# A change to a kernel

A Trainium2 kernel in raw Bass. Each change is traced through the code before it is run; then its result is given, and at the end why.

## The inputs

From the reference program:

~~~python
D_MODEL = 1024
BATCH = 1
SEQ = 256
DEPTH = 2
N_A_LAYERS = DEPTH // 2
N_B_LAYERS = DEPTH - N_A_LAYERS
PLE_DIM = 256
DN_ALPHA = (2.0 * DEPTH) ** 0.25
DN_BETA = (8.0 * DEPTH) ** -0.25
NORM_EPS = 1e-5
ML_HEADS = 8
ML_QK_DIM = D_MODEL // (2 * ML_HEADS)
ML_V_DIM = D_MODEL // ML_HEADS
ML_CHUNK = 64
ML_Q_END = ML_HEADS * ML_QK_DIM
ML_K_END = 2 * ML_HEADS * ML_QK_DIM
ML_V_END = ML_K_END + ML_HEADS * ML_V_DIM
ML_I_END = ML_V_END + ML_HEADS
ML_F_END = ML_I_END + ML_HEADS
ML_IN_COLS = ML_F_END + D_MODEL
MLA_HEADS = 8
MLA_NOPE_DIM = 128
MLA_ROPE_DIM = 64
MLA_V_DIM = 128
MLA_KV_RANK = 256
MLA_Q_RANK = 384
ROPE_THETA = 10000.0
ATTN_BLOCK = 128
PEER_HEADS = 8
PEER_N_KEYS = 128
PEER_N_EXPERTS = PEER_N_KEYS * PEER_N_KEYS
PEER_KEY_DIM = 256
PEER_HALF = PEER_KEY_DIM // 2
PEER_TOPK = 16
PEER_BLOCK = 128
DEPTH_2 = 1
HEAD_DIM = 64
NSA_HEADS = 8
NSA_KV_GROUPS = 2
NSA_REP = NSA_HEADS // NSA_KV_GROUPS
SB_HEADS = 8
CMP_BLOCK = 32
CMP_STRIDE = 16
def setup_inputs(seed=0):
    out = dict(first_inputs(seed))
    for name, value in second_inputs(seed + 1).items():
        if name != "x":
            out[name + "_2"] = value
    return out
def setup_inputs(seed=0):
    import zlib
    import numpy as np
    out = dict(_drawn_inputs(seed))
    spreads = {}
    factors = {'a_hn_g': 3.9,
     'kv_norm_g': 7.589,
     'b_q_norm_g': 8.0,
     'cmp_pos_k_2': 194.782,
     'cmp_pos_v_2': 24.387}
    for name, (base, spread) in spreads.items():
        noise = np.random.default_rng([zlib.crc32(name.encode()), seed]).standard_normal(out[name].shape)
        drawn = base * np.exp(spread * noise) if base else spread * noise
        out[name] = __import__('jax').numpy.asarray(drawn.astype(out[name].dtype))
    for name, factor in factors.items():
        out[name] = (out[name] * factor).astype(out[name].dtype)
    return out
~~~

## The kernel

This version passes the check below. Parts that the changes do not touch are left out, as marked.

~~~python
import math
from contextlib import ExitStack
import numpy as np
import concourse.bass as bass
from concourse import mybir
F32 = mybir.dt.float32
U32 = mybir.dt.uint32
I32 = mybir.dt.int32
ALU = mybir.AluOpType
ACT = mybir.ActivationFunctionType
AX = mybir.AxisListType.X
P = 128
D = 1024
T = 256
TB = T // P
KC = D // P
# ... lines 17 to 20 left out
H = 8
# ... lines 22 to 42 left out
FC = FF // P
SCALE = 1.0 / math.sqrt(HD)
# ... lines 45 to 50 stand in the diff
    with ExitStack() as ctx:
        program(nc, a, out, ctx, dbg or {})
def program(nc, a, out, ctx, dbg):
    def sb(name, shape, dt=F32):
        return ctx.enter_context(nc.sbuf_tensor(name, shape, dt))
    sems = {}
    def sem(name):
        if name not in sems:
            sems[name] = ctx.enter_context(nc.semaphore(name))
        return sems[name]
    ring = sb("ring", [P, NW, SLOT])
    arena = sb("arena", [P, SLOTS * 2 * D])
    qreg = sb("qreg", [P, 4096])
    sreg = sb("sreg", [P, 4096])
    xt = sb("x_tok", [P, TB, D])
    yt = sb("y_tok", [P, TB, D])
    xT = sb("xT", [P, KC, T])
    lnp = sb("lnp", [P, 2, D])
    ident = sb("ident", [P, P])
    identa = sb("identa", [P, P])
    ones = sb("ones", [P, P])
    upper = sb("upper", [P, P])
    maskT = sb("maskT", [P, 384])
    maskS = sb("maskS", [P, 384])
    keep = sb("keep", [P, 384])
    maskQ = sb("maskQ", [P, 384])
    iota16 = sb("iota16", [P, 16])
    bnst = sb("bnst", [P, 2, 6])
    mv = sb("mv", [P, 2])
    var = sb("var", [P, 16])
    sdv = sb("sdv", [P, 16])
    rstd = sb("rstd", [P, 16])
    psum = [ctx.enter_context(nc.psum_tensor(f"bank{b}", [P, 512], F32)) for b in range(8)]
    def carve(region, parts=P):
        at = [0]
        def take(*shape, p=parts):
            n = int(np.prod(shape))
            v = region[0:p, at[0]:at[0] + n]
            at[0] += n
            assert at[0] <= region.shape[1], (at, region.shape)
            if len(shape) > 1:
                names = "abcd"[:len(shape)]
                v = v.rearrange(f"p ({' '.join(names)}) -> p {' '.join(names)}",
                                **{k: s for k, s in zip(names, shape)})
            return v
        return take
    bank_full = [sem(f"bank_full{b}") for b in range(8)]
    bank_free = [sem(f"bank_free{b}") for b in range(8)]
    slot_loaded = [sem(f"slot_loaded{i}") for i in range(NW)]
    place = {}
    uses = [0] * 8
    def full(eng, name):
        b, k = place[name]
        eng.wait_ge(bank_full[b], k + 1)
        return psum[b]
    def moved(eng, name):
        b, k = place[name]
# ... lines 108 to 113 stand in the diff
        def __init__(self, eng, name):
            self.eng, self.sem, self.n = eng, sem(name), 0
# ... lines 116 to 124 left out
    A = dict(qT=c(4, T), kT=c(4, T), v=c(TB, H, 129), og=c(TB, D), h=c(TB, H, 128),
             negM=c(H, 384), Pm=c(2, 384), tm=c(2, 384), hT=c(KC, T), g=c(D))
    c = carve(sreg)
    A.update(sel=c(H, P, p=8), ig=c(T, p=8), xf=c(T, p=8), ax=c(T, p=8), ex=c(T, p=8), lf=c(T, p=8),
             B=c(T, p=8), a=c(T, p=8), M=c(T, p=8), nM=c(T, p=8), m=c(T, p=8))
    c = carve(qreg)
    A.update(acol=c(TB, H), enm=c(TB, H), den=c(2, 2), rden=c(2, 2), st=c(TB * H, 6),
             mu=c(16), t1=c(16), t2=c(16), bif=c(2, p=8))
# ... lines 133 to 146 left out
    eidx = sb("eidx", [P, TB, PAIRS], U32)
    gate = sb("gate", [P, TB, PAIRS])
    gsum = sb("gsum", [P, UH])
    grec = sb("grec", [P, UH])
    idc = sb("idc", [P, SLOTS], U32)
    gcur = sb("gcur", [P, SLOTS])
    dots = sb("dots", [P, SLOTS])
    glu = sb("glu", [P, SLOTS])
# ... lines 155 to 157 left out
    M = dict(knT=c(H, T), v=c(TB, D), qnT=c(H, T), oT=c(H, T), krm=c(4, 2, T), ckvT=c(2, T),
             cqT=c(3, T), R=c(2, 2, T), K12=c(2, T), t=c(4, T))
    c = carve(sreg)
    M.update(E=c(3, 384), PT=c(4, 384), ckv=c(KV_RANK), ckv2=c(KV_RANK))
# ... lines 162 to 167 stand in the diff
    rsum = sb("rsum", [P, 3, 2])
    rrec = sb("rrec", [P, 3, 2])
    c = carve(arena)
    N = dict(qT=c(4, T), ksT=c(2, T), kwT=c(2, T), vs=c(TB, P), vw=c(TB, P), qbT=c(4, T), kbT=c(4, T),
             vb=c(TB, 512), sgm=c(16, T), oaT=c(4, T), obT=c(4, T), g1=c(D), g2=c(D), sbk=c(4, 384),
             sbp=c(2, 384))
    sbk, sbp = N["sbk"], N["sbp"]
    c = carve(qreg)
    N.update(E=c(3, 384), PT=c(4, 384), bh=c(2, 384), dist=c(384))
# ... lines 177 to 183 stand in the diff
    kcv = c(4, T)
    c = carve(arena[:, :])
    F = dict(hid=c(FC, T))
    NX = 8
    @block.tensor
    def _(pe):
        n_open = [0]
        held = set()
        def open_(name):
            b = n_open[0] % 8
            n_open[0] += 1
            k = uses[b]
            uses[b] += 1
            place[name] = (b, k)
            if k:
                pe.wait_ge(bank_free[b], k)
            return psum[b]
        def close(ins, name):
            ins.then_inc(bank_full[place[name][0]], 1)
        def mm(o, l, r, start=True, stop=True):
            return nc.tensor.matmul(o, l, r, start=start, stop=stop)
        nw = [0]
        def take(src, kc, n, p=P):
            i = nw[0]
            nw[0] += 1
            s = i % NW
            rec = dict(kind="w", src=src, slot=s, i=i, kc=kc, n=n, p=p, done=None)
            loads.append(rec)
            pe.wait_ge(slot_loaded[s], 16 * (i // NW + 1))
            v = ring[0:p, s, 0:kc * n].rearrange("p (k n) -> p k n", k=kc)
            return v, rec
# ... lines 215 to 220 stand in the diff
            return w[:, c0:c0 + n].rearrange("(k p) n -> p k n", p=P)
        def featT(name, w, src, cols, kc, rhs=None, m=P):
            o = open_(name)
            for k in range(kc):
                l = w[:, k, cols] if isinstance(cols, slice) else cols(k)
                ins = mm(o[0:m, 0:T], l, src[:, k, :], k == 0, k == kc - 1)
            close(ins, name)
        def tok(name, src, w, tb, n, kc, wk=0, cols=slice(None)):
            o = open_(name)
            for k in range(kc):
                ins = mm(o[:, 0:n], src[:, k, tb * P:(tb + 1) * P], w[:, k, cols], k == 0, k == kc - 1)
            close(ins, name)
        def transposes(name, src, dst_chunks, tbs, ready, base):
            for tb in tbs:
                pe.wait_ge(ready, base + tb + 1)
                for g0 in range(0, dst_chunks, 4):
                    g1 = min(g0 + 4, dst_chunks)
                    nm = f"{name}_{tb}_{g0 // 4}"
                    o = open_(nm)
                    for k in range(g0, g1):
                        ins = nc.tensor.transpose(o[:, (k - g0) * P:(k - g0 + 1) * P],
                                                  src[:, tb, k * P:(k + 1) * P], ident[:, :])
                    close(ins, nm)
        def await_T(name, chunks=KC):
# ... lines 245 to 256 stand in the diff
        w, rec = take(rows(win, A_G, 2 * H), KC, 2 * H)
        featT("gi", w, xT, slice(0, H), KC, m=H)
        featT("gf", w, xT, slice(H, 2 * H), KC, m=H)
# ... lines 260 to 265 stand in the diff
        pe.wait_ge(sem("gates"), 1)
        o = open_("acol")
        for tb in range(TB):
            nc.tensor.transpose(o[:, tb * H:tb * H + H], A["a"][:, tb * P:(tb + 1) * P], ident[0:H, 0:H])
            ins = nc.tensor.transpose(o[:, 16 + tb * H:16 + tb * H + H], A["m"][:, tb * P:(tb + 1) * P],
                                      ident[0:H, 0:H])
        close(ins, "acol")
        for j in range(4):
            o = open_(f"nb{j}")
            for e in range(2):
# ... lines 276 to 285 stand in the diff
                moved(pe, f"q{h // 2}")
                moved(pe, f"k{h // 2}")
            o = open_(f"mS{h}")
            mm(o[:, 0:T], A["kT"][r, h // 2, 0:P], A["qT"][r, h // 2, :])
            close(mm(o[:, T:384], A["kT"][r, h // 2, P:T], A["qT"][r, h // 2, P:T]), f"mS{h}")
        def mO(h):
            moved(pe, f"mS{h}")
            o = open_(f"mO{h}")
            pm = A["Pm"][:, h % 2, :]
            mm(o[:, 0:129], pm[:, 0:P], A["v"][:, 0, h, :])
            mm(o[:, 129:258], pm[:, P:T], A["v"][:, 0, h, :], True, False)
            close(mm(o[:, 129:258], pm[:, T:384], A["v"][:, 1, h, :], False, True), f"mO{h}")
        mS(0)
        mS(1)
        for tb in range(TB):
# ... lines 301 to 303 left out
        for h in range(H):
# ... lines 305 to 307 left out
            if h < 4:
                half, tb = h // TB, h % TB
                if tb == 0:
                    w, rec = take(rows(win, A_O + half * 512, 512), KC, 512)
# ... lines 312 to 321 stand in the diff
            def scores(tb, j):
# ... lines 323 to 326 left out
                o = open_(nm)
                for e in range(4):
                    ch = j * 4 + e
                    ins = mm(o[:, e * P:(e + 1) * P], pq[:, ch, tb * P:(tb + 1) * P], wk[:, 0, ch * P:(ch + 1) * P])
                close(ins, nm)
            for j in range(4):
                w, rec = take(rows(a["peer_w_q"][l], j * 512, 512), KC, 512)
                for e in range(4):
                    featT(f"pq{l}_{j * 4 + e}", w, xT, slice(e * P, (e + 1) * P), KC)
                last_use(rec, f"pq{l}_{j * 4 + 3}")
                if j == 0:
                    wk, rk = take(a["keysT"][l].unsqueeze(1), 1, 2048)
# ... lines 339 to 341 left out
            last_use(rk, f"sc{l}_1_3")
            aux(lnp[:, :, :], a["lnp"][l, 1], "lnp", (sem("x_ready"), TB * xv))
            for tb in range(TB):
                r = l * TB + tb
                nm = [f"pe{l}_{tb}_{half}" for half in range(2)]
                o = [open_(x) for x in nm]
                if r == 0:
                    pe.sem_inc(sem("row_free"), SLOTS)
                def body(it, first=False):
                    for s in range(SLOTS):
                        pe.wait_ge(sem("diag"), r * PAIRS + it * SLOTS + s + 1)
                        for half in range(2):
                            ins = mm(o[half][:, :], diag[:, s, :],
# ... lines 355 to 380 left out
        wd, rec = take(rows(a["kv_w_down_r"], 0, 512), KC, 512)
        for tb in range(TB):
# ... lines 383 to 386 left out
        wq, rec = take(rows(a["b_w_dq"][0], 0, Q_RANK), KC, Q_RANK)
        for tb in range(TB):
            tok(f"cq_{tb}", xT, wq, tb, Q_RANK, KC)
        last_use(rec, "cq_1")
        for tb in range(TB):
# ... lines 392 to 398 left out
        wu, rec = take(rows(a["kv_w_up"], 0, 2048), 2, 2048)
# ... lines 400 to 402 left out
        for half in range(2):
# ... lines 404 to 412 left out
        for half in range(2):
# ... lines 414 to 424 left out
        def lS(h):
# ... lines 426 to 431 left out
            o = open_(f"lS{h}")
            for tb in range(TB):
                c0, n = tb * P, (tb + 1) * P
                ts = slice(tb * P, (tb + 1) * P)
                mm(o[:, c0:c0 + n], M["qnT"][:, h, ts], M["knT"][:, h, 0:n], True, False)
                for e in range(2):
                    ins = mm(o[:, c0:c0 + n], M["R"][:, h // 4, e, ts], M["krm"][:, h % 4, e, 0:n], False, e == 1)
            close(ins, f"lS{h}")
        def lO(h):
# ... lines 441 to 445 left out
            o = open_(f"lO{h}")
            pt = M["PT"][:, h % 4, :]
            mm(o[:, 0:T], M["v"][:, 0, h * P:(h + 1) * P], pt[:, 0:T], True, False)
            close(mm(o[:, P:T], M["v"][:, 1, h * P:(h + 1) * P], pt[:, T:384], False, True), f"lO{h}")
# ... lines 450 to 458 left out
        lO(H - 1)
# ... lines 460 to 483 stand in the diff
        w, rec = take(rows(w_in, 0, 512), KC, 512)
# ... lines 485 to 490 stand in the diff
            o = open_(f"cmp{kv}")
            for g in range(2):
                for k in range(KC):
                    ins = mm(o[0:HD, g * T:(g + 1) * T], wB[:, k, kv * P + g * HD:kv * P + (g + 1) * HD], xT[:, k, :],
                             k == 0, k == KC - 1)
            close(ins, f"cmp{kv}")
# ... lines 497 to 508 stand in the diff
        last_use(rec, "vw1")
        for kv in range(2):
            w, rec = take(a[f"cmp_w1_{'kv'[kv]}_2"][0].rearrange("(l d) m -> d l m", d=HD), 32, P, p=HD)
# ... lines 512 to 516 left out
            o = open_(nm)
            for l in range(32):
                ins = mm(o[:, 0:2 * CW], w[:, l, :], ckin[:, 2 * kv:2 * kv + 2, l, :], l == 0, l == 31)
            close(ins, nm)
            last_use(rec, nm)
        moved(pe, "ch0")
        moved(pe, "ch1")
        o = open_("kc")
        close(mm(o[:, 0:2 * CW], N["w2"][:, 0:2, :].rearrange("p a b -> p (a b)"),
                 N["hid"].rearrange("p g n -> p (g n)")), "kc")
        o = open_("vc")
        close(mm(o[:, 0:HD], N["hidv"].rearrange("p g r n -> p (g r n)"), N["w2"][:, 2, :]), "vc")
        moved(pe, "kc")
        for ch in range(4):
            moved(pe, f"nq{ch}")
        for e in range(2):
            o = open_(f"cS{e}")
            r = slice(e * 64, e * 64 + 64)
            for tb in range(TB):
                for i in range(4):
                    ins = mm(o[:, (tb * 4 + i) * CW:(tb * 4 + i + 1) * CW], N["qT"][r, i, tb * P:(tb + 1) * P],
                             N["kc"][r, i // 2, :])
# ... lines 539 to 550 stand in the diff
        for tb in range(TB):
            ins = nc.tensor.transpose(o[:, tb * P:(tb + 1) * P],
                                      N["cE"][:, tb, :, :].rearrange("p h n -> p (h n)"), ident[:, :])
        close(ins, "cT")
        for nm in ("ks0", "ks1", "kw0", "kw1", "vs0", "vs1", "vw0", "vw1", "vc", "cT"):
            moved(pe, nm)
        def nS(i):
# ... lines 558 to 560 left out
            o = open_(f"nS{i}")
            for tb in range(TB):
                ins = mm(o[:, tb * P:tb * P + (tb + 1) * P], N["qT"][r, h // 2, tb * P:(tb + 1) * P],
                         kT[r, h // 4, 0:(tb + 1) * P])
            close(ins, f"nS{i}")
        def nO(h):
            moved(pe, f"nT{2 * h}")
            moved(pe, f"nT{2 * h + 1}")
            o = open_(f"nO{h}")
            g = h // 4
            r = slice((h % 2) * 64, (h % 2) * 64 + 64)
            mm(o[r, 0:T], N["vcm"][:, h, :], N["cPT"], True, False)
            for j in range(2):
                vv = (N["vw"] if j else N["vs"])
                pt = N["PT"][:, (2 * h + j) % 4, :]
                mm(o[r, 0:T], vv[:, 0, g * HD:(g + 1) * HD], pt[:, 0:T], False, False)
                ins = mm(o[r, P:T], vv[:, 1, g * HD:(g + 1) * HD], pt[:, T:384], False, j == 1)
            close(ins, f"nO{h}")
        for ch in range(4):
            moved(pe, f"bq{ch}")
            moved(pe, f"bk{ch}")
        for tb in range(TB):
# ... lines 583 to 662 left out
        o = {x: open_(f"dn_{x[0]}_{x[1]}") for x in names}
        for j in range(0, FC, 4):
            n = min(4, FC - j)
            w, rec = take(a["w_ffn_down_2"][0][j * P:(j + n) * P, :].rearrange("(k p) n -> p k n", p=P), n, D)
            for x in names:
                for k in range(n):
                    ins = mm(o[x][:, :], F["hid"][:, j + k, x[0] * P:(x[0] + 1) * P],
                             w[:, k, x[1] * 512:x[1] * 512 + 512], j + k == 0, j + k == FC - 1)
                if j + n == FC:
                    close(ins, f"dn_{x[0]}_{x[1]}")
            if j + n < FC:
                ins.then_inc(sem("down_used"), 1)
                rec["done"] = (sem("down_used"), j // 4 + 1)
    @block.sync
    def _(sp):
# ... lines 678 to 680 left out
        for r in loads:
            if r["kind"] == "w":
                if r["i"] >= NW:
                    s, v = done_of[r["i"] - NW]
                    sp.wait_ge(s, v)
                dst = ring[0:r["p"], r["slot"], 0:r["kc"] * r["n"]].rearrange("p (k n) -> p k n", k=r["kc"])
                sp.dma_start(dst, r["src"]).then_inc(slot_loaded[r["slot"]], 16)
                done_of[r["i"]] = r["done"]
            else:
                if r["after"]:
                    sp.wait_ge(*r["after"])
                sp.dma_start(r["dst"], r["src"]).then_inc(r["sem"], 16)
        for tb in range(TB):
            sp.wait_ge(sem("out_ready"), tb + 1)
            sp.dma_start(out[tb * P:(tb + 1) * P, :], yt[:, tb, :]).then_inc(sem("out_done"), 16)
        sp.wait_ge(sem("out_done"), 16 * TB)
# ... lines 697 to 702 stand in the diff
            pool.dma_start(dst, src).then_inc(sem("small"), 16)
        for t, v in ((ident, 0.0), (ones, 1.0), (upper, 1.0), (maskT, 0.0), (maskS, 0.0), (keep, 1.0), (maskQ, 0.0)):
# ... lines 705 to 710 left out
        select(ident[:, :], [[-1, P]], 0, ALU.not_equal, 1.0, 1)
# ... lines 712 to 721 left out
        pool.tensor_scalar(identa[:, :], ident[:, :], ALPHA, None, ALU.mult).then_inc(sem("consts"), 1)
# ... lines 723 to 741 left out
        for tb in range(TB):
            gathers(0, tb)
        pool.wait_ge(sem("x_ready"), TB * 3)
        pool.dma_start(M["cg"], a["kvg"]).then_inc(sem("mla_par"), 16)
        pool.dma_start(M["qg"], a["qng"]).then_inc(sem("mla_par"), 16)
# ... lines 747 to 753 stand in the diff
                          allow_small_or_imprecise_dtypes=True))
        step.go(pool.iota(N["dist"][:, P:384], [[-1, T]], base=P, channel_multiplier=1,
                          allow_small_or_imprecise_dtypes=True))
        for tb in range(TB):
# ... lines 758 to 765 left out
        for tb in range(TB):
# ... lines 767 to 773 left out
        for tb in range(TB):
# ... lines 775 to 784 left out
    def _(act):
        step = Steps(act, "act_step")
        nsq = [0]
        def f(o, i, fn, **kw):
            return nc.scalar.activation(o, i, fn, **kw)
        def evac(name, dst, src=None, fn=ACT.Copy, **kw):
            ps = full(act, name)
            free(f(dst, ps[:, 0:T] if src is None else src(ps), fn, **kw), name)
# ... lines 793 to 796 left out
        def evac_T(name, dst, chunks=KC):
            for tb in range(TB):
                for g in range(-(-chunks // 4)):
# ... lines 800 to 805 stand in the diff
        for ch in range(4):
            evac(f"q{ch}", A["qT"][:, ch, :])
        for ch in range(4):
            evac(f"k{ch}", A["kT"][:, ch, :], scale=QK ** -0.5)
        ps = full(act, "acol")
        step.go(f(A["acol"].rearrange("p b h -> p (b h)"), ps[:, 0:16], ACT.Copy))
        free(f(A["enm"].rearrange("p b h -> p (b h)"), ps[:, 16:32], ACT.Exp, scale=-1.0), "acol")
        for half in range(2):
# ... lines 814 to 816 left out
        for h in range(H):
            act.wait_ge(sem("m_arg"), h + 1)
            f(A["tm"][:, h % 2, :], A["tm"][:, h % 2, :], ACT.Exp).then_inc(sem("m_exp"), 1)
# ... lines 820 to 822 left out
        for half in range(2):
# ... lines 824 to 827 left out
        evac_T("hT", A["hT"])
        for tb in range(TB):
            sqrt(1)
        def peer(l, xv):
# ... lines 832 to 835 left out
            def gate_exp(n):
                act.wait_ge(sem("gate_arg"), l * TB * UNITS + n + 1)
                f(tsv[:, :, :], tsv[:, :, :], ACT.Exp).then_inc(sem("gate_exp"), 1)
# ... lines 839 to 875 left out
        for tb in range(TB):
# ... lines 877 to 879 left out
        for tb in range(TB):
# ... lines 881 to 886 left out
        for half in range(2):
            for tb in range(TB):
                evac(f"kvv_{tb}_{half}", M["v"][:, tb, half * 512:half * 512 + 512], lambda ps: ps[:, :])
        for half in range(2):
            for j in range(4):
                evac(f"qn{half * 4 + j}", M["qnT"][:, half * 4 + j, :])
        def softmax_exp(i, E, ready, done, pool_of):
            act.wait_ge(sem(ready), i + 1)
            for tb in range(TB):
                c0 = tb * P
                c1 = c0 + (tb + 1) * P
                ins = f(E[:, i % 3, c0:c1], E[:, i % 3, c0:c1], ACT.Exp, bias=rmax[:, i % 3, tb:tb + 1],
                        accum_out=rsum[:, i % 3, tb:tb + 1])
                if tb == 0:
                    step.go(ins)
            ins.then_inc(sem(done), 1)
        def lT(h):
            if h >= 4:
                full(act, f"lO{h - 4}")
            evac(f"lT{h}", M["PT"][:, h % 4, :], lambda ps: ps[:, 0:384])
        for h in range(H):
# ... lines 908 to 910 left out
            if h >= 2:
                evac(f"lO{h - 2}", M["oT"][:, h - 2, :])
        lT(H - 1)
        for h in (H - 2, H - 1):
            evac(f"lO{h}", M["oT"][:, h, :])
        for tb in range(TB):
# ... lines 917 to 924 stand in the diff
            for tb in range(TB):
                for g in range(2):
                    ps = full(act, f"{name}_{tb}_{g}")
                    for e in range(4):
                        k = 4 * g + e
                        ins = f(xT[:, k, tb * P:(tb + 1) * P], ps[:, e * P:(e + 1) * P], ACT.Identity,
                                scale=N["gs"][:, j, k:k + 1], bias=N["mod"][:, 2 * j, k:k + 1])
                        if e < 3:
                            step.go(ins)
                    free(ins, f"{name}_{tb}_{g}")
# ... lines 935 to 942 left out
        for tb in range(TB):
# ... lines 944 to 946 left out
        for tb in range(TB):
            ps = full(act, f"vw{tb}")
            step.go(f(N["vw"][:, tb, :], ps[:, 0:P], ACT.Copy))
            free(f(N["ga"][:, tb, :], ps[:, P:152], ACT.Sigmoid), f"vw{tb}")
        evac("ch0", N["hid"], lambda ps: ps[:, 0:2 * CW].rearrange("p (g n) -> p g n", g=2), fn=ACT.Gelu_apprx_tanh)
        evac("ch1", N["hidv"], lambda ps: ps[:, 0:2 * CW].rearrange("p (g n) -> p g n", g=2).unsqueeze(2)
             .broadcast_to([P, 2, 4, CW]), fn=ACT.Gelu_apprx_tanh)
# ... lines 954 to 965 stand in the diff
                full(act, f"nO{(i - 4) // 2}")
# ... lines 967 to 973 left out
        def break_logs(h):
            if h:
                act.wait_ge(sem("keep"), h)
            evac(f"bS{h}", sbk[:, 0, :], lambda ps: ps[:, 0:384], scale=SCALE)
            moved(act, f"bS{h}")
            step(f(sbk[:, 1, :], sbk[:, 0, :], ACT.Abs))
            step(f(sbk[:, 1, :], sbk[:, 1, :], ACT.Exp, scale=-1.0))
            f(sbk[:, 1, :], sbk[:, 1, :], ACT.Ln, bias=1.0).then_inc(sem("b_log"), 1)
        def break_exp(h):
            act.wait_ge(sem("b_arg"), h + 1)
            f(sbp[:, h % 2, :], sbp[:, h % 2, :], ACT.Exp).then_inc(sem("broken"), 1)
# ... lines 985 to 1016 left out
    def _(dve):
        v = nc.vector
        step = Steps(dve, "dve_step")
# ... lines 1020 to 1025 left out
        def add_eps(cols, scale, eps):
            v.tensor_scalar(var[:, 0:cols], var[:, 0:cols], scale, eps, ALU.mult, ALU.add
                            ).then_inc(sem("var_ready"), 1)
        def layer_norm(tb, src, frees=()):
            for half in range(2):
                step.go(v.bn_stats(bnst[:, half, :], src[half]))
# ... lines 1032 to 1035 left out
            for half in range(2):
                ins = v.tensor_scalar(yt[:, tb, half * 512:half * 512 + 512], src[half], mv[:, 0:1], rstd[:, 0:1],
                                      ALU.subtract, ALU.mult)
                if frees:
                    free(ins, frees[half])
# ... lines 1041 to 1048 left out
        def residual_norm(name):
            for tb in range(TB):
                for half in range(2):
                    cs = slice(half * 512, half * 512 + 512)
                    ps = full(dve, f"{name}_{tb}_{half}")
                    free(v.scalar_tensor_tensor(yt[:, tb, cs], xt[:, tb, cs], ALPHA, ps[:, :], ALU.mult, ALU.add),
# ... lines 1055 to 1060 stand in the diff
        free(v.tensor_scalar(A["ig"], ps[0:H, 0:T], A["bif"][:, 0:1], None, ALU.add), "gi")
        ps = full(dve, "gf")
        free(v.tensor_scalar(A["xf"], ps[0:H, 0:T], A["bif"][:, 1:2], None, ALU.add), "gf")
# ... lines 1064 to 1069 left out
        step(v.tensor_tensor_scan(A["m"], A["B"], A["ex"], 0.0, ALU.mult, ALU.add))
        step(v.tensor_tensor(A["a"], A["ig"], A["m"], ALU.subtract))
# ... lines 1072 to 1077 stand in the diff
            for e in range(2):
                step.go(v.tensor_tensor(A["negM"][:, 2 * j + e, 0:T], ps[:, e * T:(e + 1) * T], maskT[:, 0:T], ALU.add))
# ... lines 1080 to 1082 left out
            free(ins, nm)
# ... lines 1084 to 1091 left out
        def m_fin(h):
            ps = full(dve, f"mO{h}")
# ... lines 1094 to 1100 left out
            step.go(v.tensor_scalar(A["h"][:, 0, h, :], o2[:, 0, 0:128], r_[:, 0:1], None, ALU.mult))
            free(v.tensor_scalar(A["h"][:, 1, h, :], o2[:, 1, 0:128], r_[:, 1:2], None, ALU.mult), f"mO{h}")
# ... lines 1103 to 1110 stand in the diff
            if h >= 2:
                full(dve, f"mO{h - 2}")
            free(v.tensor_tensor(A["Pm"][:, h % 2, :], A["tm"][:, h % 2, :], ps[:, 0:384], ALU.mult), f"mS{h}")
            if h + 2 < H:
                moved(dve, f"mS{h}")
# ... lines 1116 to 1121 stand in the diff
        step.go(v.tensor_tensor(A["mu"], st[:, :, 1], st[:, :, 4], ALU.add))
        step.go(v.tensor_tensor(A["t1"], st[:, :, 1], st[:, :, 4], ALU.subtract))
# ... lines 1124 to 1132 left out
        for tb in range(TB):
# ... lines 1134 to 1137 left out
            step.wait()
            hv = A["h"][:, tb, :, :].rearrange("p h n -> p (h n)")
# ... lines 1140 to 1146 stand in the diff
                    for i in range(n):
                        step.go(v.match_replace(scores[:, i, :], vals[:, i, 0:8], scores[:, i, :], -3.0e38))
# ... lines 1149 to 1158 left out
        def choose(l, n):
# ... lines 1160 to 1163 left out
            for h in range(UH):
                step.go(v.tensor_tensor(cand[:, h, :].rearrange("p (i j) -> p i j", i=16),
                                        v1[:, 2 * h, :].unsqueeze(2).broadcast_to([P, 16, 16]),
                                        v1[:, 2 * h + 1, :].unsqueeze(1).broadcast_to([P, 16, 16]), ALU.add))
# ... lines 1168 to 1173 left out
            v.tensor_tensor(tsv[:, :, :], tsv[:, :, :], gsum[:, :].unsqueeze(2).broadcast_to([P, UH, 16]),
# ... lines 1175 to 1179 left out
            for e in range(2):
                step(v.tensor_tensor(eq, p12f[:, e, :, :].unsqueeze(3).broadcast_to([P, UH, 16, 16]),
# ... lines 1182 to 1215 left out
        def peer(l):
# ... lines 1217 to 1234 left out
            for tb in range(TB):
# ... lines 1236 to 1239 left out
                src = [full(dve, x)[:, :] for x in nm]
# ... lines 1241 to 1260 left out
        for dst, shift in ((M["w1"], 0.0), (M["w2"], 0.25)):
# ... lines 1262 to 1274 left out
        for tb in range(TB):
            moved(dve, f"ckv_{tb}")
            step.go(v.tensor_tensor_reduce(out=M["oT"][:, tb, :], in0=yt[:, tb, 0:KV_RANK], in1=yt[:, tb, 0:KV_RANK],
                                           scale=1.0, scalar=0.0, op0=ALU.mult, op1=ALU.add,
                                           accum_out=M["ssq"][:, tb:tb + 1]))
# ... lines 1280 to 1289 left out
        for tb in range(TB):
            v.scalar_tensor_tensor((M["ckv"] if tb == 0 else M["ckv2"]), yt[:, tb, 0:KV_RANK], rstd[:, tb:tb + 1], M["cg"],
                                   ALU.mult, ALU.mult).then_inc(sem("ckv_ready"), 1)
        for tb in range(TB):
# ... lines 1294 to 1308 left out
        tt = [M["oT"][:, j, :] for j in range(4)]
# ... lines 1310 to 1318 left out
        for half in range(2):
            for e in range(2):
                ps = full(dve, f"qr{half}_{e}")
                free(v.tensor_copy(M["t"][:, e, :], ps[:, 0:T]), f"qr{half}_{e}")
# ... lines 1323 to 1325 left out
        def sm_max(nm, i, E, scale, bias, ready, before):
            ps = full(dve, nm)
            if before:
                full(dve, before)
            free(v.scalar_tensor_tensor(E[:, i % 3, :], ps[:, 0:384], scale, bias, ALU.mult, ALU.add), nm)
# ... lines 1331 to 1341 left out
        for h in range(H):
            sm_max(f"lS{h}", h, M["E"], MLA_SCALE, maskQ[:, :], "l_max", f"lT{h - 3}" if h >= 3 else None)
# ... lines 1344 to 1350 stand in the diff
            for tb in range(TB):
                step.go(v.tensor_tensor_reduce(out=yt[:, tb, :], in0=xt[:, tb, :], in1=xt[:, tb, :], scale=1.0,
                                               scalar=0.0, op0=ALU.mult, op1=ALU.add, accum_out=var[:, tb:tb + 1]))
# ... lines 1354 to 1356 left out
        dve.wait_ge(sem("x_ready"), TB * 6)
# ... lines 1358 to 1380 stand in the diff
            for g in range(2):
# ... lines 1382 to 1384 left out
                for hf in range(2):
                    ins = v.tensor_tensor(ckin[:, i, hf * 16:hf * 16 + 16, 0:NCMP], base[:, :, hf:hf + NCMP],
                                          pc[:, hf * 16:hf * 16 + 16].unsqueeze(2).broadcast_to([HD, 16, NCMP]), ALU.add)
                    if (g, hf) != (1, 1):
                        step.go(ins)
            ins.then_inc(sem("ckin_ready"), 1)
        ps = full(dve, "vc")
        free(v.tensor_tensor(N["vcm"], ps[:, 0:HD].unsqueeze(1).broadcast_to([P, H, HD]),
                             N["m8"].unsqueeze(2).broadcast_to([P, H, HD]), ALU.mult), "vc")
        cE = N["cE"].rearrange("p b h n -> p (b h) n")
        cmx = N["cmx"].rearrange("p b h -> p (b h)")
        csm = N["csm"].rearrange("p b h -> p (b h)")
        crc = N["crc"].rearrange("p b h -> p (b h)")
        for e in range(2):
            ps = full(dve, f"cS{e}")
            free(v.scalar_tensor_tensor(N["cE"].rearrange("p b (i e) n -> p (b i) e n", e=2)[:, :, e, :],
# ... lines 1401 to 1405 left out
        step(v.tensor_reduce(cmx, cE, AX, ALU.max))
        v.tensor_tensor(cE, cE, cmx.unsqueeze(2).broadcast_to([P, 16, CW]), ALU.subtract).then_inc(sem("c_arg"), 1)
        dve.wait_ge(sem("c_exp"), 1)
        step(v.tensor_reduce(csm, cE, AX, ALU.add))
        step(v.reciprocal(crc, csm))
        for tb in range(TB):
            moved(dve, f"vw{tb}")
            ga = N["ga"][:, tb, :].rearrange("p (h e) -> p h e", e=3)
# ... lines 1414 to 1419 stand in the diff
        def n_item(i):
# ... lines 1421 to 1427 left out
        def break_sums(h):
            z1 = sbp[:, h % 2, :]
            ps = full(dve, f"bL{h}")
            free(v.tensor_tensor(z1, z1, ps[:, 0:384], ALU.add), f"bL{h}")
            moved(dve, f"bL{h}")
            dve.sem_inc(sem("b_arg"), 1)
        def break_keep(h):
            z, z1, lk = sbk[:, 0, :], sbp[:, h % 2, :], sbk[:, 2 + h % 2, :]
            dve.wait_ge(sem("b_log"), h + 1)
            if h >= 2:
                full(dve, f"bO{h - 2}")
# ... lines 1439 to 1474 left out
        for tb in range(TB):
# ... lines 1476 to 1486 left out
        for tb in range(TB):
# ... lines 1488 to 1538 left out
~~~

## The check

Each version is built for the chip and then run in the instruction-level simulator with its race detector on. The run must end, and the outputs must be finite and agree with the reference within bounds. A version can fail by a data race, a semaphore race, a deadlock, NaN or inf, wrong values, a read of memory that it has not written, or a refusal by the build. The simulator fills memory that was never written with NaN and refuses most reads of bytes that still belong to an earlier tile.

## Change 1, to the kernel above

~~~diff
--- before.py
+++ after.py
@@ -45,6 +45,8 @@
 SLOPES = [2.0 ** (-8.0 * (i + 1) / H) for i in range(H)]
 FAR = 1e33
 NEG = -1e30
+ADA_COLS = (0, 1, 2, 3, 6, 7, 8, 9)
+ADA_GATES = (4, 5, 10, 11)
 SLOT = 4096
 NW = 4
 def build(nc, a, out, dbg=None):
@@ -108,6 +110,7 @@
         eng.wait_ge(bank_free[b], k + 1)
     def free(ins, name):
         ins.then_inc(bank_free[place[name][0]], 1)
+    ada_order, ada_at = [], {}
     loads = []
     block = ctx.enter_context(nc.Block())
     class Steps:
@@ -162,6 +165,10 @@
     c = carve(qreg)
     M.update(cq=c(TB, Q_RANK), cg=c(KV_RANK), qg=c(Q_RANK), ang=c(T), cos=c(T), sin=c(T), w1=c(T),
              w2=c(T), w3=c(T), posf=c(T), ssq=c(4), sm=c(2, 8))
+    cT = sb("cT", [P, KC])
+    scT = sb("silu_cT", [P, KC])
+    adac = sb("ada_columns", [P, 4, KC])
+    junk = sb("junk", [P, P])
     posi = sb("posi", [P, T], I32)
     invf = sb("invf", [P, 1])
     rmax = sb("rmax", [P, 3, 2])
@@ -177,7 +184,7 @@
     c = carve(sreg)
     N.update(cb=c(TB, H, CW), cE=c(TB, H, CW), cPT=c(T), vcm=c(H, HD), cdist=c(TB, CW), hid=c(2, CW), hidv=c(2, 4, CW),
              kc=c(2, CW), ga=c(TB, 24), w2=c(3, HD), m8=c(8), rv=c(2), cmx=c(TB, H), csm=c(TB, H),
-             crc=c(TB, H), cT=c(KC), scT=c(KC), mod=c(4, KC), bada=c(4, KC), ng=c(2, KC), gs=c(2, KC),
+             crc=c(TB, H), mod=c(4, KC), bada=c(4, KC), ng=c(2, KC), gs=c(2, KC),
              posc=c(2, 32, p=64))
     c = carve(N["sgm"].rearrange("p a b -> p (a b)"), 64)
     ckin = c(4, 32, CW)
@@ -215,6 +222,19 @@
         def last_use(rec, name):
             b, k = place[name]
             rec["done"] = (bank_full[b], k + 1)
+        def ada_load(j):
+            i = nw[0]
+            nw[0] += 1
+            rec = dict(kind="w", src=rows(a["w_ada_2"][0], j * 512, 512), slot=i % NW, i=i, kc=KC, n=512, p=P, done=None)
+            loads.append(rec)
+            ada_order.append(j)
+            ada_at[j] = (i % NW, 16 * (i // NW + 1), rec)
+        def ada_sum(j):
+            slot, _, rec = ada_at[j]
+            pe.wait_ge(sem("ada_part"), ada_order.index(j) + 1)
+            o = open_(f"ada{j}")
+            close(mm(o[:, :], ones[:, :], ring[:, slot, (KC - 1) * 512:KC * 512]), f"ada{j}")
+            last_use(rec, f"ada{j}")
         def aux(dst, src, key, after=None):
             loads.append(dict(kind="aux", dst=dst, src=src, sem=sem(key), after=after))
         def rows(w, c0, n):
@@ -245,12 +265,17 @@
             for tb in range(TB):
                 for g in range(-(-chunks // 4)):
                     moved(pe, f"{name}_{tb}_{g}")
-        def out_proj(name, srcT, w_dram):
+        def out_proj(name, srcT, w_dram, ada=()):
             for half in range(2):
                 w, rec = take(rows(w_dram, half * 512, 512), KC, 512)
+                if half == 1:
+                    for j in ada:
+                        ada_load(j)
                 for tb in range(TB):
                     tok(f"{name}_{tb}_{half}", srcT, w, tb, 512, KC)
                 last_use(rec, f"{name}_{TB - 1}_{half}")
+            for j in ada:
+                ada_sum(j)
         pe.wait_ge(sem("consts"), 1)
         pe.wait_ge(sem("xT_loaded"), 16)
         win = a["a_w_in"][0]
@@ -260,6 +285,7 @@
         last_use(rec, "gf")
         for nm, c0 in (("q", 0), ("k", H * QK)):
             w, rec = take(rows(win, c0, 512), KC, 512)
+            ada_load(ADA_COLS[nm == "k"])
             for ch in range(4):
                 featT(f"{nm}{ch}", w, xT, slice(ch * P, (ch + 1) * P), KC)
             last_use(rec, f"{nm}3")
@@ -276,10 +302,13 @@
                 ins = mm(o[:, e * T:(e + 1) * T], A["sel"][:, 2 * j + e, :], A["nM"][:, :])
             close(ins, f"nb{j}")
         for half in range(2):
+            ada_sum(ADA_COLS[half])
             w, rec = take(rows(win, A_V + half * 512, 512), KC, 512)
+            ada_load(ADA_COLS[2 + half])
             for tb in range(TB):
                 tok(f"v_{tb}_{half}", xT, w, tb, 512, KC)
             last_use(rec, f"v_1_{half}")
+        ada_sum(ADA_COLS[2])
         def mS(h):
             r = slice((h % 2) * 64, (h % 2) * 64 + 64)
             if h % 2 == 0:
@@ -312,10 +341,12 @@
                 tok(f"og_{tb}_{half}", xT, w, tb, 512, KC)
                 if tb == TB - 1:
                     last_use(rec, f"og_{tb}_{half}")
+            if h == 4:
+                ada_sum(ADA_COLS[3])
         transposes("hT", A["h"].rearrange("p a b c -> p a (b c)"), KC, range(TB), sem("h_ready"), 0)
         await_T("hT")
         aux(lnp[:, :, :], a["lnp"][0, 0], "lnp")
-        out_proj("mix0", A["hT"], a["a_w_out"][0])
+        out_proj("mix0", A["hT"], a["a_w_out"][0], ADA_COLS[4:6])
         def peer(l, xv):
             transposes(f"xT{xv}", xt, KC, range(TB), sem("x_ready"), TB * (xv - 1))
             await_T(f"xT{xv}")
@@ -460,24 +491,9 @@
         for h in range(H):
             moved(pe, f"lO{h}")
         aux(lnp[:, :, :], a["lnp"][1, 0], "lnp", (sem("x_ready"), TB * 2))
-        out_proj("mix1", M["oT"], a["b_w_out"][0])
+        out_proj("mix1", M["oT"], a["b_w_out"][0], ADA_COLS[6:8])
         peer(1, 4)
         ple(1, 5)
-        pe.wait_ge(sem("silu_c"), 1)
-        for j in range(12):
-            w, rec = take(rows(a["w_ada_2"][0], j * 512, 512), KC, 512)
-            part = j // 2
-            nm = f"ada{j}"
-            o = open_(nm)
-            if part in (2, 5):
-                for k in range(KC):
-                    ins = mm(o[:, :], N["scT"][:, k:k + 1].broadcast_to([P, P]), w[:, k, :], k == 0, k == KC - 1)
-            else:
-                for e in range(4):
-                    for k in range(KC):
-                        ins = mm(o[:, e:e + 1], w[:, k, e * P:(e + 1) * P], N["scT"][:, k:k + 1], k == 0, k == KC - 1)
-            close(ins, nm)
-            last_use(rec, nm)
         transposes("xT6", yt, KC, range(TB), sem("xn_ready"), 0)
         await_T("xT6")
         w_in = a["w_in_2r"]
@@ -485,6 +501,7 @@
         for ch in range(4):
             featT(f"nq{ch}", w, xT, slice(ch * P, (ch + 1) * P), KC)
         last_use(rec, "nq3")
+        ada_load(ADA_GATES[0])
         w, rec = take(rows(w_in, 512, 512), KC, 512)
         wB = w
         for kv in range(2):
@@ -497,12 +514,15 @@
         for g in range(2):
             featT(f"ks{g}", w, xT, slice(256 + g * P, 256 + (g + 1) * P), KC)
         last_use(rec, "ks1")
+        ada_load(ADA_GATES[1])
+        ada_sum(ADA_GATES[0])
         w, rec = take(rows(w_in, 1024, 384), KC, 384)
         for g in range(2):
             featT(f"kw{g}", w, xT, slice(g * P, (g + 1) * P), KC)
         for tb in range(TB):
             tok(f"vs{tb}", xT, w, tb, P, KC, cols=slice(2 * P, 3 * P))
         last_use(rec, "vs1")
+        ada_sum(ADA_GATES[1])
         w, rec = take(rows(w_in, 1408, 152), KC, 152)
         for tb in range(TB):
             tok(f"vw{tb}", xT, w, tb, 152, KC)
@@ -539,12 +559,14 @@
             close(ins, f"cS{e}")
         for nm, c0 in (("bq", 1560), ("bk", 2072)):
             w, rec = take(rows(w_in, c0, 512), KC, 512)
+            ada_load(ADA_GATES[2 + (nm == "bk")])
             for ch in range(4):
                 featT(f"{nm}{ch}", w, xT, slice(ch * P, (ch + 1) * P), KC)
             last_use(rec, f"{nm}3")
         w, rec = take(rows(w_in, 2584, 512), KC, 512)
         for tb in range(TB):
             tok(f"bv{tb}", xT, w, tb, 512, KC)
+            ada_sum(ADA_GATES[2 + tb])
         last_use(rec, "bv1")
         pe.wait_ge(sem("cprobs"), 1)
         o = open_("cT")
@@ -697,6 +719,7 @@
     @block.gpsimd
     def _(pool):
         step = Steps(pool, "pool_step")
+        pool.dma_start(cT[:, :], a["cT"]).then_inc(sem("c_loaded"), 16)
         for dst, src in ((xt[:, :, :], a["x"].rearrange("(b p) d -> p b d", p=P)),
                          (A["bif"][:, :], a["bif"]), (A["g"][:, :], a["hng"]),
                          (posi[:, :], a["pos"]), (invf[:, :], a["invf"])):
@@ -747,7 +770,7 @@
         for tb in range(TB):
             gathers(1, tb)
         pool.wait_ge(sem("x_ready"), TB * 5)
-        for dst, src in ((N["cT"], a["cT"]), (N["bada"], a["badaT"]), (N["ng"], a["ngT"]),
+        for dst, src in ((N["bada"], a["badaT"]), (N["ng"], a["ngT"]),
                          (N["posc"], a["posc"]), (N["w2"], a["cmp_w2"]), (N["g1"], a["bg1"]), (N["g2"], a["bg2"])):
             pool.dma_start(dst, src).then_inc(sem("hyb_par"), 16)
         step.go(pool.iota(N["dist"][:, 0:P], [[-1, P]], base=0, channel_multiplier=1,
@@ -800,6 +823,8 @@
                     n = min(4, chunks - 4 * g)
                     evac(f"{name}_{tb}_{g}", dst[:, 4 * g:4 * g + n, tb * P:(tb + 1) * P],
                          lambda ps, n=n: ps[:, 0:n * P].rearrange("p (k t) -> p k t", k=n))
+        act.wait_ge(sem("c_loaded"), 16)
+        f(scT[:, :], cT[:, :], ACT.Silu).then_inc(sem("silu_c"), 1)
         act.wait_ge(sem("abs_ready"), 1)
         step(f(A["ex"], A["ax"], ACT.Exp, scale=-1.0))
         f(A["lf"], A["ex"], ACT.Ln, bias=1.0).then_inc(sem("log1p"), 1)
@@ -917,8 +942,6 @@
             sqrt(1)
         peer(1, 4)
         ple(1, 5)
-        act.wait_ge(sem("hyb_par"), 16 * 7)
-        f(N["scT"], N["cT"], ACT.Silu).then_inc(sem("silu_c"), 1)
         sqrt(2)
         act.wait_ge(sem("mod_ready"), 1)
         def evac_norm(name, j):
@@ -954,12 +977,12 @@
         evac("kc", N["kc"], lambda ps: ps[:, 0:2 * CW].rearrange("p (g n) -> p g n", g=2))
         for ch in range(4):
             evac(f"bq{ch}", N["qbT"][:, ch, :])
+        act.wait_ge(sem("c_arg"), 1)
+        f(N["cE"], N["cE"], ACT.Exp).then_inc(sem("c_exp"), 1)
         for ch in range(4):
             evac(f"bk{ch}", N["kbT"][:, ch, :])
         for tb in range(TB):
             evac(f"bv{tb}", N["vb"][:, tb, :], lambda ps: ps[:, :])
-        act.wait_ge(sem("c_arg"), 1)
-        f(N["cE"], N["cE"], ACT.Exp).then_inc(sem("c_exp"), 1)
         evac("cT", N["cPT"])
         def nT(i):
             if i >= 4:
@@ -1055,6 +1078,33 @@
                          f"{name}_{tb}_{half}")
                     moved(dve, f"{name}_{tb}_{half}")
                 layer_norm(tb, [yt[:, tb, 0:512], yt[:, tb, 512:1024]])
+        def ada_part(j):
+            slot, loaded, _ = ada_at[j]
+            dve.wait_ge(slot_loaded[slot], loaded)
+            w = ring[:, slot, :].rearrange("p (k n) -> p k n", k=KC)
+            step(v.tensor_scalar(w[:, 0, :], w[:, 0, :], scT[:, 0:1], None, ALU.mult))
+            for k in range(1, KC):
+                ins = v.scalar_tensor_tensor(w[:, k, :], w[:, k, :], scT[:, k:k + 1], w[:, k - 1, :], ALU.mult, ALU.add)
+                if k < KC - 1:
+                    step(ins)
+            ins.then_inc(sem("ada_part"), 1)
+        def ada_column(j):
+            ps = full(dve, f"ada{j}")
+            at = ADA_COLS.index(j)
+            for e in range(4):
+                ins = v.tensor_tensor_reduce(out=junk[:, :], in0=ps[:, e * P:(e + 1) * P], in1=ident[:, :], scale=1.0,
+                                             scalar=0.0, op0=ALU.mult, op1=ALU.add,
+                                             accum_out=adac[:, at // 2, (at % 2) * 4 + e:(at % 2) * 4 + e + 1])
+                if e < 3:
+                    step(ins)
+            free(ins, f"ada{j}")
+            moved(dve, f"ada{j}")
+        def ada_gate(j):
+            i = ADA_GATES.index(j)
+            g = (N["g1"] if i < 2 else N["g2"])[:, (i % 2) * 512:(i % 2) * 512 + 512]
+            ps = full(dve, f"ada{j}")
+            free(v.tensor_tensor(g, ps[:, :], g, ALU.add), f"ada{j}")
+            moved(dve, f"ada{j}")
         dve.wait_ge(sem("small"), 16 * 5)
         v.memset(A["v"][:, :, :, 128:129], 1.0).then_inc(sem("v_ones"), 1)
         ps = full(dve, "gi")
@@ -1072,6 +1122,8 @@
         step(v.tensor_tensor_scan(A["M"], A["a"], A["a"], 0.0, ALU.max, ALU.max))
         step(v.tensor_tensor(A["m"], A["m"], A["M"], ALU.add))
         v.tensor_scalar(A["nM"], A["M"], -1.0, None, ALU.mult).then_inc(sem("gates"), 1)
+        dve.wait_ge(sem("silu_c"), 1)
+        ada_part(ADA_COLS[0])
         for j in range(4):
             nm = f"nb{j}"
             ps = full(dve, nm)
@@ -1103,8 +1155,12 @@
             moved(dve, f"mO{h}")
             for tb in range(TB):
                 step.go(v.bn_stats(A["st"][:, tb * H + h, :], A["h"][:, tb, h, :]))
+        ada_part(ADA_COLS[1])
+        ada_column(ADA_COLS[0])
         m_arg(0)
         m_arg(1)
+        ada_part(ADA_COLS[2])
+        ada_column(ADA_COLS[1])
         for h in range(H):
             dve.wait_ge(sem("m_exp"), h + 1)
             ps = full(dve, f"mS{h}")
@@ -1116,6 +1172,12 @@
                 m_arg(h + 2)
             if h:
                 m_fin(h - 1)
+            if h == 1:
+                ada_column(ADA_COLS[2])
+            if h == 2:
+                ada_part(ADA_COLS[3])
+            if h == 5:
+                ada_column(ADA_COLS[3])
         m_fin(H - 1)
         step.wait()
         st = A["st"]
@@ -1140,7 +1202,11 @@
             step(v.tensor_tensor(hv, hv, A["g"], ALU.mult))
             dve.wait_ge(sem("og_ready"), 1)
             v.tensor_tensor(hv, hv, A["og"][:, tb, :], ALU.mult).then_inc(sem("h_ready"), 1)
+        for j in ADA_COLS[4:6]:
+            ada_part(j)
         residual_norm("mix0")
+        for j in ADA_COLS[4:6]:
+            ada_column(j)
         def top16(vals, idx, scores, n):
             for lo in (0, 8):
                 if lo:
@@ -1344,7 +1410,11 @@
             if h:
                 sm_norm(h - 1, M["E"], "l_exp", "probs")
         sm_norm(H - 1, M["E"], "l_exp", "probs")
+        for j in ADA_COLS[6:8]:
+            ada_part(j)
         residual_norm("mix1")
+        for j in ADA_COLS[6:8]:
+            ada_column(j)
         peer(1)
         ple(1)
         def rms_stats():
@@ -1358,23 +1428,15 @@
         rms_stats()
         for tb in range(TB):
             v.tensor_scalar(yt[:, tb, :], xt[:, tb, :], rstd[:, tb:tb + 1], None, ALU.mult).then_inc(sem("xn_ready"), 1)
-        dve.wait_ge(sem("hyb_par"), 16 * 7)
-        for j in range(12):
-            part, hf = j // 2, j % 2
-            nm = f"ada{j}"
-            ps = full(dve, nm)
-            if part in (2, 5):
-                g = (N["g1"] if part == 2 else N["g2"])[:, hf * 512:hf * 512 + 512]
-                free(v.tensor_tensor(g, ps[:, :], g, ALU.add), nm)
-            else:
-                q = {0: 0, 1: 1, 3: 2, 4: 3}[part]
-                free(v.tensor_tensor(N["mod"][:, q, hf * 4:hf * 4 + 4], ps[:, 0:4], N["bada"][:, q, hf * 4:hf * 4 + 4],
-                                     ALU.add), nm)
-        for j in range(12):
-            moved(dve, f"ada{j}")
+        dve.wait_ge(sem("hyb_par"), 16 * 6)
+        step(v.tensor_tensor(N["mod"], adac[:, :, :], N["bada"], ALU.add))
         step.go(v.scalar_tensor_tensor(N["gs"][:, 0, :], N["mod"][:, 1, :], 1.0, N["ng"][:, 0, :], ALU.add, ALU.mult))
         v.scalar_tensor_tensor(N["gs"][:, 1, :], N["mod"][:, 3, :], 1.0, N["ng"][:, 1, :], ALU.add, ALU.mult
                                ).then_inc(sem("mod_ready"), 1)
+        ada_part(ADA_GATES[0])
+        ada_part(ADA_GATES[1])
+        for j in ADA_GATES[:2]:
+            ada_gate(j)
         dve.wait_ge(sem("hyb_const"), 1)
         for kv in range(2):
             moved(dve, f"cmp{kv}")
@@ -1414,6 +1476,9 @@
             step(v.scalar_tensor_tensor(N["crc"][:, tb, :], N["crc"][:, tb, :], N["rv"][:, tb:tb + 1], ga[:, :, 0],
                                         ALU.mult, ALU.mult))
         v.tensor_tensor(cE, cE, crc.unsqueeze(2).broadcast_to([P, 16, CW]), ALU.mult).then_inc(sem("cprobs"), 1)
+        for j in ADA_GATES[2:]:
+            ada_part(j)
+            ada_gate(j)
         def gcol(i):
             h, e = i // 2, i % 2
             return N["ga"][:, :, h * 3 + 1 + e]
~~~

### Trace

1. Inventory in diff order.
   - `ADA_COLS`, `ADA_GATES`, and the build-time `ada_order`, `ada_at`.
   - New SBUF: `cT`, `scT` [P,8], `adac` [P,4,8], `junk` [P,128]. `cT`/`scT` leave the `sreg` carve.
   - PE helpers `ada_load`, `ada_sum`: ring slots, a PSUM bank, semaphore `ada_part`.
   - `out_proj` gains loads and sums; further calls go in the q/k, v, og, mix0 and mix1 phases.
   - The 12-trip ada loop and PE's `silu_c` wait are removed; gate loads go in the nq/ks/vs and bq/bk/bv phases.
   - Pool: `cT` DMA first on `c_loaded`; one fewer `hyb_par` DMA.
   - ACT: Silu first; `cE` Exp ahead of the bk evacuations.
   - DVE: `ada_part`, `ada_column`, `ada_gate` and their calls; wait 16*7 becomes 16*6; `mod` comes from `adac`.

2. Arithmetic. The load puts row k*128+p at `w[p,k,:]`. `ada_part` forms the sum over k of `w[p,k,:]*scT[p,k]` and leaves it in `w[:,7,:]`. `ada_sum` reads `(KC-1)*512:KC*512` = 3584:4096, which is k=7. A ones matmul sums over partitions and gives every output partition all 512 columns. `ada_column` multiplies block e by `ident` and reduces, so partition p gets column e*128+p, as the removed matmuls did. For j=6, `index` is 4, giving `adac[:,2,0:4]`, the old q=2, hf=0. For j=9, index 7 gives `adac[:,3,4:8]`. All 32 columns get written before `mod` reads them. Gates 4, 5 go to the halves of g1 and 10, 11 to those of g2.

3. Operands. `tensor_tensor_reduce` input: one PSUM tensor and SBUF `ident`, outputs in SBUF. The Trainium skill's PSUM page allows a VectorE instruction at most one PSUM tensor, which holds. The in-place ring multiply-add has two SBUF inputs that both start at partition 0. The matmul output is 512 fp32, one bank.

4. Are same-engine dependencies inside `ada_part` ordered? Each k below 7 goes through `step(ins)`, which is the waiting form used for dependent chains; k=7 carries `ada_part`. The skill's VectorE page warns that DRAIN does not protect read-after-write; these waits cover it. In `ada_column`, `junk` is rewritten with a step between trips, and `moved(dve, ...)` closes e=3.

5. Does `ada_part` count match? Load order: cols 0,1,2,3 (q, k, v0, v1), 4:6 (mix0), 6:8 (mix1), gates 0,1,2,3. DVE part order is the same, so `ada_order.index(j)+1` is exactly the increment of that part.

6. Ring, first phase: i0 gates, i1 q, i2 col0, i3 k, i4 col1, i5 v0, i6 col2, i7 v1, i8 col3, i9 og0, i10 og1, i11/i12 mix0, i13/i14 cols 4,5. Load i6 waits for i2's sum, i8 for i4's, i10 for i6's, i12 for i8's. PE sums col0 after nb3; DVE does part 0 after `gates` and `silu_c`, needing no later PE work. Col1: i4 waits for gf only. Part 2 needs i6, hence the col0 sum, already issued. A reload is held by `bank_full` of the sum, which followed `ada_part`, so DVE writes, PE read and DMA write are ordered. The DMA page's warning about two DMAs sharing a semaphore is met, since the next load of a slot waits on consumption of the former.

7. Banks, first phase: gi..k3 are opens 0-9, acol 10, nb 11-14, ada0 15 (bank 7), v_0_0 16, v_1_0 17, ada1 18 (bank 2, needs acol moved), v half 1 19-20, ada2 21 (bank 5), mS0 22, mS1 23 (bank 7). mS1 needs `ada_column(0)`, which DVE runs before `m_arg(0)`. Bank 5 returns at open 29; DVE frees ada2 at h==1 after `m_fin(0)`, needing only mO0. The exact order in lines 305-307 is left out, but either order of mS(h+2) and mO(h) leaves ada2 freed without open 29. PE sums col3 at h==4; DVE part 3 is at h==2 and its column at h==5. No cycle.

8. mix0: i13 waits for og0, i14 for og1. DVE performs both parts before `residual_norm`; PE sums after the four toks, and the columns follow. The six opens do not need each other's banks. mix1 has the same form; its two preceding weights are left out, but they are consumed before attention output. DVE columns precede `peer`.

9. Who writes `cT`? Pool's DMA; ACT waits 16 on `c_loaded`, then Silu increments `silu_c`, and DVE waits before its first use of `scT`. `ident` and `ones`: PE waits `consts` at its start and DVE reads `ident` only behind PE's bank_full.

10. Removed waits. PE's `silu_c` wait used to imply the w2 DMA. Now PE reads `N["w2"]` after `await_T("xT6")`; those evacuations follow ACT's `mod_ready` wait, and DVE increments that after `hyb_par` 96. Six DMAs give 96. `posc`, `bada`, `ng`, `g1`, `g2` are likewise behind DVE's wait.

11. Hybrid ring, with nq = n: gate4 n+1, wB n+2, gate5 n+3, kw n+4, vw n+5 (needs gate4's sum), cmp n+6 and n+7 (needs gate5's sum). PE sums gate4 before kw and gate5 after vs1, and DVE performs both parts straight after `mod_ready`, before waiting on cmp. Then bq n+8, gate10 n+9 (needs vw), bk n+10, gate11 n+11 (needs ch1), bv n+12 (needs bq3). DVE handles part and gate 10, then 11, after `cprobs`; PE sums 10 after bv0, 11 after bv1, then waits `cprobs`. Consistent.

12. Could ACT's moved Exp stall? ACT waits `c_arg` after bq3; DVE needs only vc, cS0, cS1, which PE issued before bq. bk0-3 take the banks of kc, vc, cS0, cS1, and bv0, gate10, bv1, gate11 those of bq0-3; all are freed before `c_arg` or by DVE before it. The old order would have left DVE later; this one opens no cycle.

13. Space: growth is 32+32+128+512 = 704 bytes per partition. Several constants that size the allocations are left out, so the total cannot be formed; the `sreg` carve shrinks by 16 floats.

14. Weighing. The riskiest access is the in-place DVE overwrite of a ring slot, closed by `pe.wait_ge(sem("ada_part"), ...)` and `last_use(rec, f"ada{j}")`. No fault follows from the printed lines; the remaining doubt is the unseen space total and unseen `hyb_par` waits. The forecast is a pass.

Verdict before the run: it passes the check (chance of passing: 83 in 100).

### Result

The version passed the check.

## Why change 1 passed

A near version deadlocked:

~~~text
DeadlockException: Deadlock detected!
simulate(): machine quiescent with 25 timeline(s) still parked — deadlock:
  core 0 I-2074: parked on SemWait { wait: SyncWait { sync_type: semaphore, id: 123, ant_name: Some("ada_part"), wait_mode: sem_ge_imm, wait_value: Some(11), wait_reg: None }, receive_overhead_ns: 12 }
  core 0 I-3335: parked on SemWait { wait: SyncWait { sync_type: semaphore, id: 104, ant_name: Some("bank_full4"), wait_mode: sem_ge_imm, wait_value: Some(31), wait_reg: None }, receive_overhead_ns: 0 }
[cut]
~~~

From that version to this one:

~~~diff
--- before.py
+++ after.py
@@ -978,10 +978,10 @@
         for ch in range(4):
             evac(f"bq{ch}", N["qbT"][:, ch, :])
+        act.wait_ge(sem("c_arg"), 1)
+        f(N["cE"], N["cE"], ACT.Exp).then_inc(sem("c_exp"), 1)
         for ch in range(4):
             evac(f"bk{ch}", N["kbT"][:, ch, :])
         for tb in range(TB):
             evac(f"bv{tb}", N["vb"][:, tb, :], lambda ps: ps[:, :])
-        act.wait_ge(sem("c_arg"), 1)
-        f(N["cE"], N["cE"], ACT.Exp).then_inc(sem("c_exp"), 1)
         evac("cT", N["cPT"])
         def nT(i):
~~~

The order could most easily have broken around gate column 10. After `bv0`, PE runs `ada_sum(ADA_GATES[2 + tb])`, which waits for `ada_part`. Eight column parts and gates 4 and 5 come first, so gate 10 is part 11. DVE runs that part only after issuing `cprobs`, behind `dve.wait_ge(sem("c_exp"), 1)`. ACT supplies `c_exp` with the `cE` Exp.

Here that Exp stands after the `bq` evacuations and before `bk` and `bv`. Its `c_arg` needs `vc`, `cS0` and `cS1`, all of which PE issues before `bq`. So the Exp, the softmax tail and part 11 can finish without `bv1`.

In the near version ACT must first run `evac(f"bv{tb}", ...)` for both blocks. PE opens `bv1` only after the sum of gate 10. PE waits for DVE, DVE for ACT's Exp, ACT for PE's `bv1`. I-2074, parked on `ada_part` at 11, is that sum. I-3335, on `bank_full4` at 31, is likely SP waiting for that same sum before it reloads gate 10's ring slot; the message does not name the engine. Moving the Exp is the only difference, and it removes the ACT edge. The rule comes from the code: each engine runs its stream in order, so a wait blocks everything behind it.

On a chip. No chip run of this version is shown, and a pass in the simulator leaves that open.

The trace in hindsight. The forecast was right. Steps 11 and 12 decided it: loads, banks and the `c_arg` inputs were followed for the new order.

Step 12 is false in "The old order would have left DVE later": with the Exp behind `bv1`, DVE never reaches part 11, because `bv1` follows the sum that waits for it. The moved lines therefore remove a deadlock here and are not a matter of timing, and step 14 ranked the ring overwrite as riskiest instead.

Step 4 rested on the unprinted `Steps` body, step 7 on the left-out order of `mS` and `mO`, step 8 on left-out weights, step 13 on left-out constants. The build settles the space doubt, and the simulator pass the doubt over `hyb_par` waits for the checker.

To carry over. When a change puts a cross-engine wait between two products of one engine, list what the awaited engine needs first and check that no third engine must consume the later product before supplying it.
